# A change to a kernel

A Trainium2 kernel in Tile. Each change is traced through the code before it is run; then its result is given, and at the end why.

## The inputs

From the reference program:

~~~python
D_MODEL = 1024
BATCH = 1
SEQ = 1024
DEPTH = 2
CTX_LEN = 256
GRID_W = 64
BLOCK = 128
WINDOW = 128
ROPE_BASE = 10000.0
EPS = 1e-6
N_MOD = 6
D_FF = 4 * D_MODEL
A_HEADS = 4
A_HEAD_DIM = D_MODEL // 8
A_WIDTH = A_HEADS * A_HEAD_DIM
A_GATES = 4 * A_HEADS
B_HEADS = 8
B_KV_HEADS = 2
B_HEAD_DIM = D_MODEL // 16
B_WIDTH = B_HEADS * B_HEAD_DIM
B_KV_WIDTH = B_KV_HEADS * B_HEAD_DIM
AB_IN = 4 * A_WIDTH + A_GATES + B_WIDTH + 2 * B_KV_WIDTH
AB_OUT = A_WIDTH + B_WIDTH
C_HEADS = 8
C_KV_HEADS = 2
C_HEAD_DIM = D_MODEL // 8
C_WIDTH = C_HEADS * C_HEAD_DIM
C_KV_WIDTH = C_KV_HEADS * C_HEAD_DIM
C_IN = C_WIDTH + 2 * C_KV_WIDTH
kernel_name = 'hybrid_mlstm_swa_axial_gqa_dit'
_drawn_inputs = setup_inputs
def setup_inputs(seed: int = 0) -> dict:
    key = jax.random.key(seed)
    ks = jax.random.split(key, 24)
    n_even = (DEPTH + 1) // 2
    n_odd = DEPTH // 2
    f32 = jnp.float32
    nrm = lambda k, shape, scale: jax.random.normal(k, shape, f32) * scale
    gain = lambda k, shape: 1.0 + 0.05 * jax.random.normal(k, shape, f32)
    gate_b = jnp.concatenate([
        nrm(ks[9], (n_even, A_HEADS), 0.1),
        jax.random.uniform(ks[10], (n_even, A_HEADS), f32, 3.0, 6.0),
        nrm(ks[11], (n_even, A_HEADS), 0.1),
        jax.random.uniform(ks[12], (n_even, A_HEADS), f32, 3.0, 6.0)], axis=-1)
    return {
        'x': nrm(ks[0], (BATCH, SEQ, D_MODEL), 1.0),
        'c': nrm(ks[1], (BATCH, D_MODEL), 1.0),
        'ctx': nrm(ks[2], (BATCH, CTX_LEN, D_MODEL), 1.0),
        'c_ctx': nrm(ks[3], (D_MODEL,), 1.0),
        'ada_w': nrm(ks[4], (DEPTH, D_MODEL, N_MOD * D_MODEL), 0.5 * D_MODEL ** -0.5),
        'ada_b': nrm(ks[5], (DEPTH, N_MOD * D_MODEL), 0.02),
        'norm1_g': gain(ks[6], (DEPTH, D_MODEL)),
        'norm2_g': gain(ks[7], (DEPTH, D_MODEL)),
        'ab_w_in': nrm(ks[8], (n_even, D_MODEL, AB_IN), D_MODEL ** -0.5),
        'ab_gate_b': gate_b,
        'mlstm_norm_g': gain(ks[13], (n_even, A_WIDTH)),
        'swa_q_norm_g': gain(ks[14], (n_even, B_HEAD_DIM)),
        'swa_k_norm_g': gain(ks[15], (n_even, B_HEAD_DIM)),
        'swa_sink': nrm(ks[16], (n_even, B_HEADS), 0.5),
        'ab_w_out': nrm(ks[17], (n_even, AB_OUT, D_MODEL), AB_OUT ** -0.5),
        'c_w_in': nrm(ks[18], (n_odd, D_MODEL, C_IN), D_MODEL ** -0.5),
        'c_q_norm_g': gain(ks[19], (n_odd, C_HEAD_DIM)),
        'c_k_norm_g': gain(ks[20], (n_odd, C_HEAD_DIM)),
        'c_w_out': nrm(ks[21], (n_odd, C_WIDTH, D_MODEL), C_WIDTH ** -0.5),
        'mlp_w1': nrm(ks[22], (DEPTH, D_MODEL, D_FF), D_MODEL ** -0.5),
        'mlp_w2': nrm(ks[23], (DEPTH, D_FF, D_MODEL), D_FF ** -0.5),
    }
def setup_inputs(seed=0):
    import zlib
    import numpy as np
    out = dict(_drawn_inputs(seed))
    spreads = {}
    factors = {'norm1_g': 3.507,
     'mlstm_norm_g': 8.0,
     'swa_q_norm_g': 8.0,
     'swa_k_norm_g': 8.0,
     'swa_sink': 8.0,
     'c_q_norm_g': 8.0,
     'c_k_norm_g': 8.0}
    for name, (base, spread) in spreads.items():
        noise = np.random.default_rng([zlib.crc32(name.encode()), seed]).standard_normal(out[name].shape)
        drawn = base * np.exp(spread * noise) if base else spread * noise
        out[name] = __import__('jax').numpy.asarray(drawn.astype(out[name].dtype))
    for name, factor in factors.items():
        out[name] = (out[name] * factor).astype(out[name].dtype)
    return out
~~~

## The kernel

This version passes the check below. Parts that the changes do not touch are left out, as marked.

~~~python
from collections import deque
from itertools import chain
from contextlib import ExitStack, nullcontext
from types import SimpleNamespace
import concourse.bass as bass
import concourse.tile as tile
from concourse import mybir
from concourse._compat import with_exitstack
F32 = mybir.dt.float32
F32R = mybir.dt.float32r
BF16 = mybir.dt.bfloat16
AF = mybir.ActivationFunctionType
# ... lines 13 to 15 left out
DRAM = bass.MemoryType.DRAM
P = 128
D = 1024
ND = D // P
CTX = 256
LAT = 1024
T = CTX + LAT
NT = T // P
# ... lines 24 to 26 left out
LGS = [(256, 512, 0), (768, 512, 0)]
NFF = 4 * D // P
V_C = 0
V_AB = V_C + 16
V_N1 = V_AB + 96
# ... lines 32 to 57 left out
PG = 1024
H = PG // 2
NF = 8592
class Area:
    def __init__(self, big=None, base=0, end=None):
        self.big, self.at, self.end, self.tags = big, base, end, {}
    def place(self, tag, aps):
        self.tags[tag] = [list(aps), 0]
    def tile(self, shape, dtype, tag, name=None, bufs=1):
        n = 1
        for k in shape[1:]:
            n *= k
        if tag not in self.tags:
            self.place(tag, cuts(self.big, n, *(self.at + i * n for i in range(bufs))))
            self.at += n * bufs
            assert self.end is None or self.at <= self.end, (tag, self.at)
        t = self.tags[tag]
        ap = t[0][t[1] % len(t[0])][: shape[0], :n]
        t[1] += 1
        if len(shape) > 2:
            names = [f"d{i}" for i in range(len(shape) - 1)]
            ap = ap.rearrange(
                f"p ({' '.join(names)}) -> p {' '.join(names)}", **dict(zip(names[:-1], shape[1:-1]))
            )
        return ap
def cuts(big, n, *offs):
    return [big[:, o : o + n] for o in offs]
# ... lines 85 to 87 left out
    def tile(self, tag, name=None, shape=(P, 512)):
        b, i = self.tags[tag]
        self.tags[tag][1] += 1
        b = b[i % len(b)]
        return self.big[: shape[0], b * 512 : b * 512 + shape[1]]
class Kernel:
    def __init__(self, ctx, tc, a, out):
        self.ctx, self.tc, self.nc, self.a, self.out = ctx, tc, tc.nc, a, out
    def pool(self, ctx, name, **kw):
        kw.setdefault("bufs", 1)
        return ctx.enter_context(self.tc.tile_pool(name=name, reuse_waits="tile", **kw))
    def area(self, base, end=None):
        return Area(self.F, base, end)
    def banks(self, **tags):
        return Banks(self.psum, **tags)
    def arena(self):
        self.F = self.pool(self.ctx, "fp").tile([P, NF], F32, tag="F", name="F")
        self.px = self.pool(self.ctx, "px")
        self.ph = self.pool(self.ctx, "ph")
        wp = self.pool(self.ctx, "pw")
# ... lines 108 to 120 left out
    def consts(self):
# ... lines 122 to 129 left out
        self.asel2 = cp.tile([P, 2], F32, tag="asel2", name="asel2")
        nc.vector.tensor_tensor(self.asel2, self.asel[:, 0:2], self.asel[:, 2:4], op=ALU.add)
        self.ones = cp.tile([P, P], F32, tag="ones", name="ones")
        nc.vector.memset(self.ones, 1.0)
# ... lines 134 to 138 left out
        for name, v in (("eps", EPS), ("zero", 0.0), ("one", 1.0), ("q64", -0.5 * 4.1588830833596715), ("q128", -0.5 * 4.852030263919617)):
            t = cp.tile([P, 1], F32, tag="k" + name, name="k" + name)
            nc.vector.memset(t, v)
            self.kc[name] = t
        self.mod = [cp.tile([P, 48, 2], F32, tag=f"mod{l}", name=f"mod{l}") for l in range(2)]
        self.gs = {}
# ... lines 145 to 228 stand in the diff
        t = self.cp.tile([P, ND, 2], F32, tag=f"gs{layer}{which}", name=f"gs{layer}{which}")
        g = self.v((V_N1 if which == 1 else V_N2) + 8 * layer, 8)
        m = self.mod[layer][:, (i + 1) * 8 : (i + 2) * 8, :]
        for vv in range(1 if (layer, which) == (1, 2) else 2):
            nc.vector.scalar_tensor_tensor(t[:, :, vv], m[:, :, vv], 1.0, g, op0=ALU.add, op1=ALU.mult)
        self.gs[layer, which] = t
    def silu_c(self):
# ... lines 236 to 241 left out
        self.cs = cp.tile([P, ND, 32], F32, tag="cs", name="cs")
        nc.gpsimd.memset(self.cs, 0.0)
        nc.vector.tensor_tensor(
            self.cs[:, :, 0:2], c.rearrange("p (k v) -> p k v", v=2), e.rearrange("p (k v) -> p k v", v=2), op=ALU.mult
# ... lines 246 to 254 left out
    def norm_stats(self, g, tp, psp, pstag):
        nc = self.nc
        t0, n, vv = g
        acc = []
        for j in range(ND):
            s = tp.tile([P, 512], F32, tag="nt", name="nsq", bufs=self.nt_bufs)
            nc.scalar.activation(s[:, :n], self.x[j][:, t0 : t0 + n], AF.Square)
            eng = nc.gpsimd if j in (1, 5) else nc.vector
            while len(acc) > 1 - j % 2 and acc and (j % 2):
                eng.tensor_tensor(s[:, :n], s[:, :n], acc.pop()[:, :n], op=ALU.add)
                eng = nc.vector
            acc.append(s)
        return self.norm_rms(g, tp, psp.tile(pstag, "nps"), acc[0])
    def sum_steps(self, g, tp, ps, dst=None):
# ... lines 269 to 280 left out
    def keep_first(self, g, rs, layer, j, parts=True):
# ... lines 282 to 297 left out
    def norm_apply(self, g, rs, layer, which, tp, chunks=range(ND), three=True):
# ... lines 299 to 302 left out
    def apply_first(self, g, rs, layer, which, tp, j, three=True):
# ... lines 304 to 307 left out
        nc.vector.scalar_tensor_tensor(
            t, self.x[j][:, t0 : t0 + n], self.gs[layer, which][:, j, vv : vv + 1], rs[:, :n],
# ... lines 310 to 315 left out
    def apply_second(self, g, layer, which, j, t, three=True):
# ... lines 317 to 319 left out
        lo = self.hlo[:, j, t0 : t0 + n]
        if j % 2 and three:
            nc.gpsimd.tensor_tensor(lo, t, h.bitcast(F32), op=ALU.subtract)
        else:
            sh = self.shift_of(g, layer, which, j)
            nc.vector.scalar_tensor_tensor(lo, t, sh, h.bitcast(F32), op0=ALU.add, op1=ALU.subtract)
# ... lines 326 to 332 stand in the diff
        w.place("whi", [self.W[i][:, :PG] for i in slots])
        w.place("wlo", [self.W[i][:, PG:] for i in slots])
        return w
    def unit(self, wp, src, n=1024, eng=None, place=None):
        nc = self.nc
        if place:
            raw, hi, lo = place
        else:
            raw, hi, lo = (wp.tile([P, 1024], F32, tag=x) for x in ("raw", "whi", "wlo"))
        nc.sync.dma_start(raw[:, :n], src)
        self.split(hi[:, :n], lo[:, :n], raw[:, :n], eng or nc.gpsimd)
        return hi, lo
    def mm3(self, ps, pairs):
        nc = self.nc
        n = len(pairs)
        for i, ((sh, sl), (mh, ml)) in enumerate(pairs):
# ... lines 349 to 351 left out
    def proj(self, psp, tag, w, t0, n):
        hi, lo = w
        ps = psp.tile(tag, "pj")
# ... lines 355 to 405 left out
    def qk_norm(self, ps, t0, n, vv, tabs, g, hd, qscale, tp, ss):
        nc = self.nc
        st = self.qk_first(ps, t0, n, None if vv else tabs, hd, tp)
# ... lines 409 to 420 left out
    def mlp(self, layer, groups, save, begin, slots, filler=None, after=None):
        dr = self.pool(self.ctx, f"hd{layer}", space=DRAM)
        tile = lambda tag, n: [dr.tile([P, n], F32, tag=f"{tag}{layer}_{b}", name=f"{tag}{layer}_{b}") for b in range(NFF // 2)]
        hd = tile("hd", 9 * H), tile("hc", 2 * CTX) if len(groups) > 2 else None
        tp, queue = Area(), deque()
# ... lines 426 to 428 left out
    def mlp_hidden(self, layer, groups, hds, begin, slots, tp, feed, filler):
        nc, a = self.nc, self.a
        F, W = self.F, self.W
        ctx = groups[2:]
        c0, c1 = (slice(t0, t0 + n) for t0, n, _ in LGS)
        psp = self.banks(A=(0, 1, 2, 3, 4, 5), N=(7, 6) if ctx else (6, 7))
        parts = [W[i][:, o : o + PG] for i in slots[:5] for o in (PG, 0)]
        hd, hc = hds
        tp.place("raw", cuts(F, PG, 0, PG, 2 * PG))
        tp.place("op", parts)
# ... lines 439 to 446 stand in the diff
        x = self.x
        nat = lambda j, c: (self.hhi[:, j, c], self.hlo[:, j, c])
        J = range(4)
        B11, B21, B22, T3 = [nat(j, c0) for j in J], [nat(j + 4, c0) for j in J], [nat(j + 4, c1) for j in J], [nat(j, c1) for j in J]
        T1 = [(self.hid_places[j], self.hid_places[j + 4]) for j in J]
        T2, T4 = [], []
        def op(src):
            o = tp.tile([P, PG], F32R, tag="op")
            o = o[:, :H], o[:, H:]
            self.split(*o, src, nc.gpsimd)
            return o
        def raws(b):
            r = []
            for f in range(2):
                t = tp.tile([P, PG], F32, tag="raw")
# ... lines 462 to 464 left out
        def sums(b, A, w):
# ... lines 466 to 489 left out
        def prod(ps, w, B, first=True, last=True):
# ... lines 491 to 496 left out
        def bank(n=512):
            return psp.tile("A", "m1")[:, :n]
        def temp(n=512):
            return tp.tile([P, n], F32, tag="u")
        def finish(src, u, dst=None):
# ... lines 502 to 507 left out
        def direct(f, w, g, tag="uc", later=None):
            t0, n, _ = g
# ... lines 510 to 530 left out
        def row_sums(b, h11, h12, h22, eng=nc.vector):
# ... lines 532 to 564 left out
        def start():
# ... lines 566 to 568 left out
            todo = deque((b, x) for b in range(2) for x in r[b][2 * (1 - b) :])
# ... lines 570 to 580 left out
            S, held, k, drains = {}, deque(), [], deque()
            def one_left(n):
                while len(drains) > n:
                    drains.popleft()()
# ... lines 585 to 594 left out
            with self.tc.manual_schedule(engines={E.PE, E.DVE, E.Activation, E.Pool}):
# ... lines 596 to 606 left out
                for b in range(2):
                    for f in range(2):
# ... lines 609 to 614 left out
                        k.append(tp.tile([P, H], F32, tag="kept"))
# ... lines 616 to 624 left out
                steps = sums(2, S, R[2])
                turns = iter((4, 6, 1, 1) if ctx else (1, 1, 1, 1))
                for b in range(2):
                    for f in range(2):
# ... lines 629 to 633 left out
                        if held:
                            first_done()
                        one_left(int(not ctx))
                        drains.append(lambda ps=ps, b=b, f=f: second_done(ps, b, f))
                        one_left(int(bool(ctx)))
                        beside(next(turns))
                        if ctx and (b, f) in ((0, 1), (1, 0)):
                            next(steps)
                        elif not ctx and (b, f) == (0, 0):
                            next(steps)
                            next(steps)
                        elif not ctx and b:
                            for _ in range((4, 2)[f]):
                                next(steps)
                for g in ctx:
                    for f in range(4):
                        direct(f, A[f // 2][2 * (f % 2) : 2 * (f % 2) + 2], g, "kept", drains)
                        one_left(int(f < 3))
                        beside(1)
                        next(steps)
                one_left(0)
# ... lines 655 to 661 stand in the diff
                tp.place("raw", cuts(F, PG, 0, PG, 2 * PG, 6 * PG))
            for _ in steps:
                pass
            return S
        def pair(b, A, nxt):
            f0, f1 = 2 * b, 2 * b + 1
            def step():
                next(nxt, None)
            def fill(k):
                if filler and b > k:
                    next(filler(fp, psp, "N"), None)
            ps, t = bank(), temp()
            prod(ps, A["11"], B11)
            nc.scalar.activation(t, ps, AF.Copy)
# ... lines 676 to 735 left out
        def ahead():
# ... lines 737 to 741 left out
            eng = nc.gpsimd
# ... lines 743 to 762 left out
        def load(b):
            if b < NFF // 2 and b not in R:
                R[b] = raws(b)
        A = start()
# ... lines 767 to 769 left out
        for b in range(2, NFF // 2):
            B = {}
# ... lines 772 to 785 left out
    def mlp_feed(self, layer, hds, tp, queue):
# ... lines 787 to 789 left out
        L, R = slice(0, H), slice(H, PG)
        nb = NFF // 2
        kinds = ("14", "56", "27", "3", "C") if hc else ("14", "3", "27", "56")
        steps = [(k, b) for k in kinds for b in range({"3": nb // 2, "C": NFF}.get(k, nb))]
        ready = {}
        def load(t, src, behind=False):
            t = t if len(src.shape) == 2 else t.rearrange("p (k n) -> p k n", k=src.shape[1])
            with self.tc.issue_after(fd.mark.ins) if behind and hc else nullcontext():
                nc.sync.dma_start(t, src)
        def load_a(k):
# ... lines 800 to 804 left out
            w = [tp.tile([P, PG], F32, tag="raw")]
# ... lines 806 to 813 left out
            else:
                e = int(kind == "27")
                w.append(tp.tile([P, PG], F32, tag="raw")[:, :H])
# ... lines 817 to 822 left out
                t = None if b % 2 else tp.tile([P, H], F32, tag="bc")
# ... lines 824 to 834 left out
        def split_a(k, eng):
            kind, b = steps[k]
            w = ready.pop((k, "a"))
            x = w[0]
            tt = lambda o, p, q, how: eng.tensor_tensor(o, p, q, op=how)
            if kind == "14":
                tt(x[:, L], x[:, L], x[:, R], ALU.add)
            elif kind == "56":
                tt(x[:, R], x[:, R], x[:, L], ALU.subtract)
                tt(x[:, L], x[:, L], w[1], ALU.add)
            elif kind == "27":
                tt(x[:, L], x[:, L], x[:, R], ALU.subtract)
                tt(x[:, R], w[1], x[:, R], ALU.add)
            o = ready[k, "A"] = [tp.tile([P, PG], F32R, tag="op") for _ in "hl"]
            self.split(*o, x, eng)
        def split_b(k, eng):
            t = ready.pop((k, "b"))
            kind, b = steps[k]
            if kind == "C":
                if b % 2 == 0:
                    o = tp.tile([P, PG], F32R, tag="oc")
                    ready["oc"] = o[:, :H], o[:, H:]
                    self.split(*ready["oc"], t, nc.gpsimd)
# ... lines 858 to 864 stand in the diff
            load_a(k)
            load_b(k)
        def more():
            k = fd.next
            if k == len(steps):
                return
            while fd.at < len(steps):
                kind = steps[fd.at][0]
                if fd.at > k + (4 if not hc or kind in ("14", "56", "27") else 1 if "3" in (kind, steps[k][0]) else 2):
# ... lines 874 to 880 stand in the diff
            free = [self.ph.tile([P, ND * T], F32, tag=t, name=t + "raw") for t in ("hhi", "hlo")]
            tp.place("raw", cuts(free[0], PG, *(i * PG for i in range(10))))
            tp.place("b", cuts(free[1], PG, *(i * PG for i in range(6))))
            tp.place("y", cuts(free[1], H, *(6 * PG + i * H for i in range(8))))
        fd.load, fd.more, fd.prepare, fd.at, fd.next = load_both, more, prepare, 3, 3
        return fd
    def mlp_out(self, layer, groups, save, slots, tp, feed, queue, after):
        nc = self.nc
        F = self.F
        nb = NFF // 2
        bank = lambda i: self.psum[:, i * 512 : i * 512 + 512]
        psp = self.banks(A=(4, 1, 3))
        L, R = slice(0, H), slice(H, PG)
        c0, c1 = (slice(t0, t0 + n) for t0, n, _ in LGS)
        gates = self.mod[layer][:, 40:48, :]
        minus = F[:, 8 * PG + CTX : 8 * PG + CTX + ND]
        nc.vector.tensor_scalar(minus, gates[:, :, 0], -1.0, None, op0=ALU.mult)
# ... lines 898 to 914 left out
        def drain(base, uses, direct, now, done):
# ... lines 916 to 936 left out
        to = {
            1: ((*C11, 1), (*C22, 1)), 2: ((*C21, 1), (*C22, -1)), 3: ((*C12, 1), (*C22, 1)),
            4: ((*C11, 1), (*C21, 1)), 5: ((*C11, -1), (*C12, 1)), 6: ((*C22, 1),), 7: ((*C11, 1),),
        }
        plan = {"14": ((1, L, 0), (4, R, 4)), "56": ((5, L, 0), (6, R, 4)), "27": ((2, R, 0), (7, L, 4)), "3": ((3, L, 0), (3, R, 0))}
        if after:
            order, done = ("14", "56", "27", "3"), {}
        else:
            order, done = ("14", "3", "27", "56"), {2: (C21,), 5: (C11, C12), 6: (C22,)}
        side = None
        for stage, kind in enumerate(order):
            ns = nb // 2 if kind == "3" else nb
            final = stage == 3
            for b in range(ns):
# ... lines 951 to 956 left out
                elif not (final and not after and b == ns - 1):
                    A, B = queue.popleft()
                    if final and not after and b == ns - 2:
                        two = [(A, B), queue.popleft()]
# ... lines 961 to 963 left out
                for m, half, base, e, A, B in work:
# ... lines 965 to 968 left out
                    if last:
                        now = (C11, C21) if after and kind == "27" else ()
                        drain(base, to[m], final, now, done.get(m, ()))
# ... lines 972 to 988 left out
        for _ in side:
# ... lines 990 to 993 left out
        for f in range(NFF):
            A, B = queue.popleft()
# ... lines 996 to 1023 left out
    def norm_steps(self, g, layer, which, tp, ps, dst=None, gap=1, three=True):
        for s in self.sum_steps(g, tp, ps, dst):
            yield
        for _ in range(gap):
# ... lines 1028 to 1045 left out
    def gates(self, kp, cbt, psp, dr, gd):
        nc = self.nc
        ta, tb = self.slot(0, F32), self.slot(1, F32R)
# ... lines 1049 to 1052 left out
        mr = kp.tile([P, T], F32R, tag="mr", name="mr")
        ir = kp.tile([P, T], F32R, tag="ir", name="ir")
# ... lines 1055 to 1059 left out
        for i in range(4):
            R = (FW, BW)[i % 2]
# ... lines 1062 to 1094 left out
        heads = lambda x: x[:, 0:80].rearrange("p (h c) -> p h c", c=NT)
# ... lines 1096 to 1105 left out
        c0 = col[:, 2:3]
        nc.vector.tensor_tensor(row, row, self.ident, op=ALU.mult)
        nc.vector.tensor_reduce(c0, row, AX.X, ALU.add)
        nc.vector.scalar_tensor_tensor(m, b, c0, m, op0=ALU.add, op1=ALU.max)
# ... lines 1110 to 1129 left out
        cb = cbt.tile([P, 2, 4, NT], F32, tag="cb")
        tq = cbt.tile([P, 2, NT, 12], F32, tag="tq")
        ps = across(4)
        for d in range(2):
            nc.vector.tensor_copy(cb[:, d], ps[:, 64 * d : 64 * d + 40].rearrange("p (h c) -> p h c", h=4))
        ps = psp.tile("G", "tqps")
# ... lines 1136 to 1141 left out
    def mixer0(self):
        nc, a = self.nc, self.a
        cp = self.cp
        dr = self.pool(self.ctx, "dr0", space=DRAM)
        mixd = [dr.tile([P, T], F32, tag=f"m0_{k}", name=f"m0_{k}") for k in range(ND)]
        ud = [[dr.tile([P, T], F32, tag=f"u{h}{i}", name=f"u{h}{i}") for i in range(4)] for h in range(4)]
# ... lines 1148 to 1150 left out
        with ExitStack() as ctx:
            kp = self.pool(ctx, "kp", side="right")
            with ExitStack() as c2:
                sp = self.sp = self.pool(c2, "sp")
                small = Area(sp.tile([P, 640], F32, tag="small", name="small"))
                wp = self.weights_ring((0, 1), (0, PG))
                psp = self.banks(A=(0, 1), B=(2, 3), Q=(4,), S=(5,), G=(4,))
                tp = self.area(6 * PG, 8 * PG)
                tb = self.area(5 * PG + H, 6 * PG)
                gd = dr.tile([4, 4, T], F32, tag="gd", name="gd")
                tr = self.F[:, 8 * PG : 8 * PG + 2 * P].rearrange("p (d q) -> p d q", d=2)
                E = mybir.EngineType
                with self.tc.manual_schedule(engines={E.PE, E.DVE, E.Activation, E.Pool, E.SP}):
                    st, qs, uw = self.front(sp, kp, small, ud, gd)
                    nc.sync.dma_start(tr, a["tri"].rearrange("d p q -> p d q"))
# ... lines 1166 to 1171 stand in the diff
                self.gps = self.banks(A=(5, 6, 7))
                heads = [self.gather(wp, tb, ud, h, 0 if h else 5, {1: uw}) for h in range(4)]
                for _ in range(2):
                    next(heads[0])
                nc.vector.tensor_copy(idb, self.ident)
                selc = small.tile([P, 1], F32, tag="selc")
                for d in range(2):
                    for h in range(4):
                        k = d * 4 + h
                        r = 64 * d + h
                        nc.vector.tensor_tensor(
                            selc, self.ident[:, r : r + 1], self.ident[:, r + 32 : r + 33], op=ALU.add
                        )
# ... lines 1185 to 1191 stand in the diff
                    k = keep.tile(list(t.shape), F32, tag=f"k{len(kept)}")
                    nc.vector.tensor_copy(k, t)
                    kept.append(k)
            self.stage_weights()
            self.mlstm(mr, ir, *kept, tri, idb, sel, mixd, ud)
        hb = self.hb = self.pool(self.ctx, "hb", side="right").tile([P, 5 * H], F32R, tag="hb", name="hb")
        self.hid = Area()
        self.hid_places = cuts(self.hidA, H, 0, H, 2 * H) + cuts(hb, H, *(i * H for i in range(5)))
# ... lines 1200 to 1202 left out
        return self.out_proj0(mixd)
    def stage_weights(self):
        wp = self.pool(self.ctx, "pw2")
        self.W += [wp.tile([P, 2 * PG], F32R, tag=f"W{i}", name=f"W{i}") for i in range(2, 6)]
        self.hidA = wp.tile([P, 3 * H], F32R, tag="hidA", name="hidA")
    def front(self, sp, kp, small, ud, gd):
        nc, a, F, W = self.nc, self.a, self.F, self.W
        self.nrs_bufs, self.nt_bufs = 3, 5
        groups = dict(zip("ABC", TGS))
        x = self.x
        sl = [sp.tile([P, T], F32, tag=f"s{i}", name=f"s{i}f") for i in range(7)]
        ring = [t[:, :PG].rearrange("p (e n) -> p e n", e=2) for t in sl]
        own = [kp.tile([P, T], F32R, tag=t, name=t + "v")[:, :PG] for t in ("mr", "ir")]
        gs = self.gs[0, 1] = self.cp.tile([P, ND, 2], F32, tag="gs01", name="gs01")
        bank = lambda b: self.psum[:, b * 512 : b * 512 + 512]
        V, K = dict(zip("ABC", map(bank, (0, 1, 2)))), dict(zip("ABC", map(bank, (3, 5, 6))))
        mod = bank(7)
# ... lines 1220 to 1228 left out
        acc = F[:, 6 * PG : 6 * PG + H]
        temps = [F[:, 5 * PG + H : 6 * PG], F[:, 6 * PG + H : 7 * PG], small.big[:, P : P + H]]
        scaled, begun, left = {}, set(), {}
        tabs = F[:, :PG], F[:, PG : 2 * PG]
        places = {"A": CTX, "B": CTX + H, "C": 0}
        heads = {}
# ... lines 1235 to 1239 left out
        sums = {**dict(zip(("kA", "kB", "kC"), map(bank, (7, 4, 0)))), **dict(zip(("qC", "qA", "qB"), map(bank, (4, 0, 1))))}
        query = dict(zip("CAB", map(bank, (5, 6, 7))))
        unit = {"A": bank(2), "B": bank(3)}
        first = {"A": bank(4), "B": bank(1), "C": bank(2)}
        KH, KL, VV, qs = [], [], [], []
# ... lines 1245 to 1482 left out
        def query_low(gh):
            s, n, vv = cut(gh[0])
            h = int(gh[1])
            src, hi = heads[gh[0]]["t"][64 * h : 64 * h + 64, :], qs[h][64 * h : 64 * h + 64, s]
# ... lines 1487 to 1492 left out
        steps = {
# ... lines 1494 to 1513 left out
        def queries(psp, pr, qs):
            w = self.unit(self.wp0, a["win0"][U_QB + pr])
            qs += [self.slot(2 * (pr % 2) + h, F32R) for h in range(2)]
            for g in TGS:
# ... lines 1518 to 1520 left out
                s = slice(t0, t0 + n)
                for h in range(2):
                    src = t[64 * h : 64 * h + 64, :n]
                    hi = qs[h][64 * h : 64 * h + 64, s]
                    nc.scalar.activation(hi, src, AF.Copy)
                    nc.gpsimd.tensor_tensor(qs[h][64 - 64 * h : 128 - 64 * h, s], src, hi.bitcast(F32), op=ALU.subtract)
                yield
        return (KH, KL, VV, queries), qs, weights["U"][2:]
    def gather(self, wp, tb, ud, h, done=0, ready={}):
        nc, a = self.nc, self.a
        for i in range(done // 3, 4):
            w = ready.get(i) if done and i in ready else self.unit(wp, a["win0"][U_M + 4 * h + i])
            for t0, n, vv in TGS[done - 3 * i if 3 * i < done else 0 :]:
                ps = self.proj(self.gps, "A", w, t0, n)
                e = tb.tile([P, 512], F32, tag="ev")
                if i == 1:
                    nc.scalar.activation(e[:, :n], ps[:, :n], AF.Copy, scale=float(P) ** -0.5)
                elif i == 3:
                    nc.scalar.activation(e[:, :n], ps[:, :n], AF.Exp, scale=-1.0)
                else:
# ... lines 1541 to 1547 stand in the diff
        mixt = self.slot(6, F32)
        pts = [self.slot(7, F32R), sp.tile([P, T], F32R, tag="s6", name="ptl")]
        def scores(pr, qs, blk):
            kv = pr // 2
            ws = psp.tile("S", "sw", (P, 1536)).rearrange("p (b n) -> p b n", b=3)
# ... lines 1553 to 1556 left out
            nm = small.tile([P, 6, 2], F32, tag="nm", bufs=4)
            for h in range(2):
                q = qs[h][:, q0 : q0 + P]
                o = ws[:, 2, h * CTX : h * CTX + CTX]
                nc.tensor.matmul(o, q, KH[kv][:, 0:CTX], start=True, stop=False)
                nc.tensor.matmul(o, q, KL[kv][:, 0:CTX], start=False, stop=True)
# ... lines 1563 to 1592 left out
        def values(pr, blk, sc, chunks, mix):
            kv = pr // 2
            nk = len(chunks)
            pt = [x.rearrange("p (k q) -> p k q", q=256) for x in pts]
            for k0 in range(0, nk, 2):
                n = min(2, nk - k0)
                ps = psp.tile("B", "pT")
                for i in range(n):
                    for h in range(2):
                        o = i * 256 + h * P
                        nc.tensor.transpose(ps[:, o : o + P], sc[:, h, (k0 + i) * P : (k0 + i + 1) * P], self.ident)
                src = ps[:, : n * 256].rearrange("p (k q) -> p k q", q=256)
                self.split(pt[0][:, k0 : k0 + n, :], pt[1][:, k0 : k0 + n, :], src, nc.vector)
            ps = psp.tile("B", "o")
            for i, c in enumerate(chunks):
                v = VV[c // 5][:, c % 5, kv, :]
                nc.tensor.matmul(ps[:, :256], v, pt[0][:, i, :], start=i == 0, stop=False)
                nc.tensor.matmul(ps[:, :256], v, pt[1][:, i, :], start=False, stop=i == nk - 1)
# ... lines 1611 to 1617 stand in the diff
        def finish(pr, blk, sc, chunks, mix):
# ... lines 1619 to 1639 stand in the diff
            if pr == 3:
                tb.place("ev", cuts(self.F, H, 5 * PG, 0, H))
# ... lines 1642 to 1649 stand in the diff
                while done < total * (pr * NT + blk + 1) // (4 * NT):
                    done += 1
                    if done % 2 or next(fill, 0) == 0:
                        next(rest, None)
            for _ in fill:
                pass
            qs = nxt
        for _ in rest:
            pass
        finish(*pend)
        for g in gates:
            pass
        return g
    def mlstm(self, mr, ir, cb, tq, tri, idb, sel, mixd, ud):
        nc, a = self.nc, self.a
        GR = ((2, 4), (6, 4), (0, 2))
        E = P + 1
        order = [list(range(NT)), [1, 0] + list(range(NT - 1, 1, -1))]
        wp = self.weights_ring((0, 1, 2, 3), (0, PG, 2 * PG))
        scr, scr2 = (self.ph.tile([P, ND * T], F32, tag=x, name=x + "s") for x in ("hhi", "hlo"))
# ... lines 1670 to 1681 left out
        tp = self.area(3 * PG, NF - 320)
        psp = self.banks(A=(0, 1), T=(2,), S=(3,), W=(4,), C=(5,), N=(6, 7))
        kts.append(tp.tile([P, NT, P], F32, tag="kt", name="kt"))
# ... lines 1685 to 1687 left out
            ps = psp.tile("T", "ml_t")
# ... lines 1689 to 1720 left out
        def outputs(h, q, k, gi):
            C, vt = Cs[h % 2], vts[h % 2]
            c0, n = GR[gi]
# ... lines 1724 to 1783 left out
            ps = psp.tile("T", "hT")
# ... lines 1785 to 1811 left out
                    ps = psp.tile("A", "wo")
# ... lines 1813 to 1821 left out
        st = states(0)
        qk = next(st)
        fill = window_out()
# ... lines 1825 to 1827 left out
        for _ in range(NT - 1):
# ... lines 1829 to 1840 left out
        psp.tags.update(self.banks(W=(4, 1)).tags)
# ... lines 1842 to 1849 left out
    def out_tile(self, psp, w, mv, i, g, late=False):
        t0, n, vv = g
        ps = psp.tile("A", "op")
        for k in range(4):
            self.out_mm(ps[:, :n], w[k], i, mv[k], k == 0, k == 3)
        done = lambda: self.residual(0, 16, i, t0, n, vv, ps)
# ... lines 1856 to 1863 left out
        a, wp = self.a, self.weights_ring((4, 5, 0, 1), (PG, 2 * PG, 0, 0))
# ... lines 1865 to 1870 left out
    def mixer1(self, xd, side):
        nc, a = self.nc, self.a
        NH, NKV, QT = 8, 2, 256
        dr = self.pool(self.ctx, "dr1", space=DRAM)
        mixd = [dr.tile([P, LAT], F32, tag=f"m1_{h}", name=f"m1_{h}") for h in range(NH)]
        psp = self.banks(A=(0, 5, 6, 7, 1, 2), Q=(3, 4))
        wk, wv = self.wk, self.wv
        KL = [[self.hid_places[4 * s + 2 * kv : 4 * s + 2 * kv + 2] for kv in range(NKV)] for s in range(2)]
# ... lines 1879 to 1889 left out
        kp = [self.area(3 * PG + 5 * H * kv, 3 * PG + 5 * H * (kv + 1)) for kv in range(NKV)]
# ... lines 1891 to 1920 left out
                ps = psp.tile("A", "vps")
# ... lines 1922 to 1935 left out
        for _ in range(ND):
# ... lines 1937 to 1941 left out
        for _ in side:
# ... lines 1943 to 1961 left out
        wp = self.weights_ring((4, 5), (0,))
# ... lines 1963 to 1972 left out
        sp = self.area(NF - 16, NF)
        qs, units = {}, {}
# ... lines 1975 to 1984 left out
            A = psp.tile("A", "pj")
# ... lines 1986 to 2040 left out
            u.acc = aw.tile([P, QT], F32, tag="acc")
# ... lines 2042 to 2090 left out
        def split_mix(t0, j, m, eng=nc.vector):
            self.split(self.hhi[:, j, t0 : t0 + 512], self.hlo[:, j, t0 : t0 + 512], m, eng)
        raw = [self.F[:, i * PG : i * PG + PG] for i in (0, 0, 1, 0)]
# ... lines 2094 to 2096 left out
        heads = {}
# ... lines 2098 to 2151 left out
        psp = self.banks(A=(0,), O=(1,), S=(3, 4, 5, 6, 7))
        ACC, S = (self.psum[:, b * 512 : e * 512] for b, e in ((2, 3), (3, 8)))
        us = {}
        fill = iter(())
# ... lines 2156 to 2199 left out
        wp = self.weights_ring((0, 1, 2, 3, 5, 4), (2 * PG, 0, PG))
        psp = self.banks(A=(1, 2, 0), B=(7, 6))
# ... lines 2202 to 2210 left out
        for g in LGS:
# ... lines 2212 to 2218 left out
            sums = self.sum_steps(g, self.nt, rs, (self.save, 0))
# ... lines 2220 to 2233 left out
    def out_proj0(self, mixd):
        nc, a = self.nc, self.a
        psp = self.banks(A=range(6), B=(7, 6))
# ... lines 2237 to 2247 left out
        for (t0, n, vv), place in zip(TGS[1:], places):
            mv[t0] = []
            for k in range(4):
                m = mp.tile([P, 512], F32, tag="mixr", bufs=4)
                nc.sync.dma_start(m[:, :n], mixd[k][:, t0 : t0 + n])
                mv[t0].append([x[:, :n] for x in place[2 * k : 2 * k + 2]])
                self.split(*mv[t0][k], m[:, :n], nc.gpsimd)
        c1, ctx = TGS[1:]
        rs = psp.tile("B", "nps")
        sums = self.sum_steps(c1, self.nt, rs, (self.save, 0))
        for i in range(ND):
            self.out_tile(psp, self.wout, mv[c1[0]], i, c1)
            s = next(sums)
        done = []
        tile = lambda i: done.append(self.out_tile(psp, self.wout, mv[ctx[0]], i, ctx, late=True))
        return SimpleNamespace(
            rs=rs, rms=lambda: self.norm_rms(c1, None, rs, s),
            tiles=[(lambda i=i: tile(i), lambda i=i: done[i]()) for i in range(ND)],
            ctx=self.norm_steps(ctx, 0, 2, self.nt, self.psum[:, 7 * 512 :], (self.save, 0), 0),
        )
def pack(inp):
    import numpy as np
    f = {k: np.asarray(v) for k, v in inp.items()}
    a = {}
    a["x"] = np.ascontiguousarray(
# ... lines 2273 to 2279 stand in the diff
    two = lambda g: np.concatenate([g, g])
    gb = np.zeros(P, np.float32)
    gbi = f["ab_gate_b"][0]
    for i, grp in enumerate((0, 2, 1, 3)):
# ... lines 2284 to 2286 left out
    vec = [
        np.stack([cols(f["c"][0]), cols(f["c_ctx"])], -1).reshape(P, 16),
# ... lines 2289 to 2292 left out
        cols(two(sqg)), cols(two(swp(sqg))), cols(two(skg)), cols(two(swp(skg))),
        cols(cqg), cols(swp(cqg)), cols(ckg), cols(swp(ckg)),
        np.broadcast_to(f["swa_sink"][0][None, :], (P, 8)),
        gb[:, None],
    ]
    a["vec"] = np.ascontiguousarray(np.concatenate(vec, 1))
    assert a["vec"].shape == (P, NV) and a["vec"].dtype == np.float32
# ... lines 2300 to 2338 left out
    r = np.arange(P)
    a["asel"] = np.stack([(r % 64 == 32 * u + v) for u in range(2) for v in range(2)], 1).astype(np.float32)
    a["ident"] = np.eye(P, dtype=np.float32)
    return a
@with_exitstack
def body(ctx: ExitStack, tc: tile.TileContext, a, out):
# ... lines 2345 to 2350 left out
    dr = k.pool(ctx, "dr", space=DRAM)
    xd = dr.tile([P, ND, LAT], F32, tag="xd", name="xd")
    saves = [dr.tile([P, ND, T], F32, tag=f"xs{l}", name=f"xs{l}") for l in range(2)]
    k.save = saves[0]
    k.open_x()
    nt = k.area(5 * PG, NF)
    k.nt = nt
    begin = k.mixer0()
# ... lines 2359 to 2367 stand in the diff
        if g == TGS[0]:
            for which in (1, 2):
                k.make_gs(1, which)
        return k.norm_steps(g, 1, 1, nt, psp.tile("A", "nps"), None if vv else (xd, CTX), gap, g != TGS[1])
# ... lines 2372 to 2376 left out
def kernel(**inputs):
    import numpy as np
    import concourse.bacc as bacc
    from concourse.bass_utils import run_bass_kernel_spmd
# ... lines 2381 to 2383 left out
    for name, v in packed.items():
        arrays[f"in_{name}"] = v
        a[name] = nc.dram_tensor(f"in_{name}", v.shape, mybir.dt.from_np(v.dtype), kind="ExternalInput").ap()
# ... lines 2387 to 2392 left out
~~~

## The check

Each version is built for the chip and then run in the instruction-level simulator with its race detector on. The run must end, and the outputs must be finite and agree with the reference within bounds. A version can fail by a data race, a semaphore race, a deadlock, NaN or inf, wrong values, a read of memory that it has not written, or a refusal by the build. The simulator fills memory that was never written with NaN and refuses most reads of bytes that still belong to an earlier tile. Tile gives a tile its slot at its first write; tiles of one tag take their slots in the order in which the code first writes them, while other ready work may be reordered; a deadlock over slots is found when the kernel is built.

## Change 1, to the kernel above

~~~diff
--- before.py
+++ after.py
@@ -145,84 +145,53 @@
         nc.scalar.preload_act_table_set("natural_log_exp_and_others")
     def v(self, i, n=1):
         return self.vec[:, i : i + n]
-    def ada_sums(self, layer, block, streams, tp, psp, tag, sums=None, marks=(3, 7), behind=None):
-        nc, a = self.nc, self.a
-        if sums:
-            acc = [[t] for t in sums]
-        else:
-            sums = [psp.tile(t, "adacc") for t in "XY"[:streams]]
-            acc = [[tp.tile([P, n], F32, tag=f"acc{v}") for _ in range(512 // n)] for v, n in enumerate((512, 256)[:streams])]
-        for k in range(ND):
-            w = tp.tile([P, 512], F32, tag="raw")
-            with self.tc.issue_after(behind.ins) if behind else nullcontext():
-                nc.sync.dma_start(w, a["ada_w"][layer, k * P : (k + 1) * P, block * 512 : block * 512 + 512])
-            for v in range(streams):
-                c = self.cs[:, k, v : v + 1]
-                if k == 0:
-                    nc.vector.tensor_scalar(sums[v], w, c, None, op0=ALU.mult)
-                elif k < ND - 1:
-                    nc.vector.scalar_tensor_tensor(sums[v], w, c, sums[v], op0=ALU.mult, op1=ALU.add)
-                else:
-                    n = 512 // len(acc[v])
-                    for i, t in enumerate(acc[v]):
-                        x = slice(i * n, i * n + n)
-                        nc.vector.scalar_tensor_tensor(t, w[:, x], c, sums[v][:, x], op0=ALU.mult, op1=ALU.add)
-            if k in marks:
+    def ada_load(self, w, layer, c, k0):
+        o = (c - 16) * P if layer == 0 else (32 + c) * P
+        n = w.shape[1]
+        self.nc.sync.dma_start(w, self.a["ada_t"][o : o + P, k0 : k0 + n])
+    def ada_sum(self, layer, c, v, w, cond, first, out):
+        m = self.mod[layer][:, c, v : v + 1]
+        init = self.v(V_AB + layer * 48 + c) if first else m
+        self.nc.vector.tensor_tensor_reduce(out, w, cond, 1.0, init, op0=ALU.mult, op1=ALU.add, accum_out=m)
+    def ada_rows(self, tiles, conds, ring, out, pace):
+        load = lambda lc: (*lc, w := ring.tile([P, PG], F32, tag="raw"), self.ada_load(w, *lc, 0))
+        todo = iter(tiles)
+        held = deque(load(lc) for lc, _ in zip(todo, range(2)))
+        yield
+        while held:
+            layer, c, w, _ = held.popleft()
+            for v, cond in enumerate(conds):
+                for h in (slice(0, H), slice(H, PG)):
+                    with pace():
+                        self.ada_sum(layer, c, v, w[:, h], cond[:, h], h.start == 0, out)
+                    yield
+            held += [load(lc) for lc, _ in zip(todo, range(1))]
+    def ada_late(self, crow, two, one, ring, banks, out):
+        nc = self.nc
+        def fill(bank, v, h):
+            t = ring.tile([P, H], F32, tag="raw")
+            nc.sync.dma_start(t, crow[v : v + 1, h * H : h * H + H].to_broadcast([P, H]))
+            nc.scalar.activation(bank, t, AF.Copy)
+        def load(layer, c, h):
+            w = ring.tile([P, H], F32, tag="raw")
+            self.ada_load(w, layer, c, h * H)
+            return w
+        for h in range(2):
+            for v in range(2):
+                fill(banks[v], v, h)
+            for n, lc in enumerate(two):
+                w = load(*lc, h)
+                for v in range(2):
+                    self.ada_sum(*lc, v, w, banks[v], h == 0, out)
+                if n % 3 == 2:
+                    yield
+        fill(banks[0], 0, 0)
+        fill(banks[1], 0, 1)
+        for n, lc in enumerate(one):
+            for h in range(2):
+                self.ada_sum(*lc, 0, load(*lc, h), banks[h], h == 0, out)
+            if n % 2:
                 yield
-        pt = psp.tile(tag, "adapt")
-        for v in range(streams):
-            n = 4 // len(acc[v])
-            for i in range(4):
-                o = 8 * v + 2 * i
-                t = acc[v][i // n][:, i % n * P : i % n * P + P]
-                nc.tensor.matmul(pt[:, o : o + 2], t, self.ones[:, 0:2], start=True, stop=True)
-        c0 = block * 4
-        for v in range(streams):
-            nc.vector.tensor_tensor(
-                self.mod[layer][:, c0 : c0 + 4, v], pt[:, 8 * v : 8 * v + 8].rearrange("p (i e) -> p i e", e=2)[:, :, 0],
-                self.v(V_AB + layer * 48 + c0, 4), op=ALU.add,
-            )
-    def ada_pieces(self, pieces, *args, behind=None, **kw):
-        for layer, block, streams, marks in pieces:
-            yield from self.ada_sums(layer, block, streams, *args, marks=marks, behind=behind, **kw)
-            behind = None
-        yield
-    def ada_quarter(self, q, tp, psp):
-        nc, a = self.nc, self.a
-        acc = tp.tile([P, 512], F32, tag="adaacc")
-        for kk in range(2):
-            ps = psp.tile("D", "adaps")
-            for e in range(2):
-                w = tp.tile([P, 2, 2, 256], F32, tag="raw")
-                k0 = 4 * kk + 2 * e
-                src = a["ada_w"][0, k0 * P : (k0 + 2) * P, 0:2048].rearrange("(k p) (b n) -> p k b n", p=P, b=2)
-                for b in range(2):
-                    nc.sync.dma_start(w[:, :, b, :], src[:, :, b, q * 256 : q * 256 + 256])
-                for i in range(2):
-                    c = 2 * e + i
-                    nc.tensor.matmul(
-                        ps[32 * c : 32 * c + 32, :], self.cs[:, k0 + i, :], w[:, i, :, :].rearrange("p b n -> p (b n)"),
-                        start=True, stop=True, tile_position=(0, 32 * c),
-                    )
-            if kk == 0:
-                nc.scalar.activation(acc, ps, AF.Copy)
-            else:
-                nc.vector.tensor_tensor(acc, ps, acc, op=ALU.add)
-        pt = psp.tile("D", "adapt")
-        for i in range(4):
-            nc.tensor.matmul(pt[:, 2 * i : 2 * i + 2], acc[:, i * P : (i + 1) * P], self.asel2, start=True, stop=True)
-        j = slice(2 * q, 2 * q + 2)
-        bc = lambda t: t.unsqueeze(2).to_broadcast([P, 2, 2])
-        ab = self.v(V_AB, 16).rearrange("p (b i) -> p b i", b=2)[:, :, j]
-        nc.vector.tensor_tensor(
-            self.mod[0][:, :16, :].rearrange("p (b i) v -> p b i v", b=2)[:, :, j, :],
-            pt[:, :8].rearrange("p (b i v) -> p b i v", b=2, v=2),
-            ab.unsqueeze(3).to_broadcast([P, 2, 2, 2]), op=ALU.add,
-        )
-        nc.vector.scalar_tensor_tensor(
-            self.gs[0, 1][:, j, :], self.mod[0][:, 8 + 2 * q : 10 + 2 * q, :], 1.0, bc(self.v(V_N1 + 2 * q, 2)),
-            op0=ALU.add, op1=ALU.mult,
-        )
     def make_gs(self, layer, which):
         nc = self.nc
         i = 0 if which == 1 else 3
@@ -326,7 +295,7 @@
     def split(self, hi, lo, src, eng):
         nc = self.nc
         nc.scalar.activation(hi, src, AF.Copy)
-        eng.tensor_tensor(lo, src, hi.bitcast(F32), op=ALU.subtract)
+        return eng.tensor_tensor(lo, src, hi.bitcast(F32), op=ALU.subtract)
     def weights_ring(self, slots, raws):
         w = self.wr = Area()
         w.place("raw", cuts(self.F, PG, *raws))
@@ -439,8 +408,7 @@
         tp.place("s", cuts(F, H, 5 * PG))
         kept, rest = (cuts(F, H, *(o + i * H for i in range(n))) for o, n in ((3 * PG, 4), (7 * PG, 2)))
         fp = Area()
-        fp.place("raw", cuts(F, H, 5 * PG + H, 6 * PG) + (rest[1:] if ctx else []))
-        fp.place("acc0", cuts(F, H, 6 * PG + H))
+        fp.place("raw", cuts(F, H, 5 * PG + H, 6 * PG, 6 * PG + H) + (rest[1:] if ctx else []))
         tp.place("kept", kept)
         tp.place("u", rest)
         tp.place("uc", cuts(F, CTX, 8 * PG))
@@ -655,7 +623,6 @@
                 beside(99)
             spare = [self.slot(i, F32) for i in (3, 7)]
             tp.place("u", kept + rest[: 1 if ctx else 2] + [c for t in spare for c in cuts(t, H, 0, H)])
-            fp.place("acc1", [t[:, PG : PG + CTX] for t in spare])
             psp.tags["A"] = [[4, 5, 6, 0, 1, 2, 3] if ctx else list(range(8)), 0]
             psp.tags["N"] = [[7], 0]
             if not ctx:
@@ -858,7 +825,7 @@
                 o = [x[:, b % 2 * CTX : b % 2 * CTX + CTX] for x in ready["oc"]]
             else:
                 o = [tp.tile([P, PG], F32R, tag="op") for _ in "hl"]
-                self.split(*o, t, eng)
+                fd.behind = self.split(*o, t, eng)
             queue.append((ready.pop((k, "A")), o))
         fd = SimpleNamespace(load_a=load_a, load_b=load_b, split_a=split_a, split_b=split_b)
         def load_both(k):
@@ -874,7 +841,8 @@
                     break
                 load_both(fd.at)
                 fd.at += 1
-            split_a(k, nc.vector)
+            with self.tc.issue_after(fd.behind.ins):
+                split_a(k, nc.vector)
             split_b(k, nc.vector)
             fd.next = k + 1
         def prepare():
@@ -1166,6 +1134,13 @@
                     nc.vector.tensor_copy(tri, tr)
                     band = self.area(8 * PG, NF).tile([P, 3 * P], F32, tag="band")
                     nc.sync.dma_start(band, a["band"])
+                self.crow = dr.tile([2, D], F32, tag="crow", name="crow")
+                with self.tc.issue_after(self.fronted.ins):
+                    for v in range(2):
+                        nc.sync.dma_start(self.crow[v].rearrange("(k p) -> p k", p=P), self.cs[:, :, v])
+                    conds = [kp.tile([P, T], F32, tag=t, name=t + "c")[:, :PG] for t in ("mr", "ir")]
+                    for v, t in enumerate(conds):
+                        nc.sync.dma_start(t, self.crow[v : v + 1, :].to_broadcast([P, D]))
                 self.wp0, self.tp0, self.qt_bufs = wp, tp, 1
                 wp.place("raw", cuts(self.F, PG, 2 * PG))
                 tb.place("ev", cuts(self.F, H, 5 * PG))
@@ -1185,7 +1160,7 @@
                         for i in range(2):
                             nc.vector.tensor_scalar(sel[:, i, k : k + 1], selc, (-1.0, 1.0)[i], None, op0=ALU.mult)
                 self.gps = psp
-                mr, ir, cb, tq = self.swa(sp, small, tb, psp, wp, mixd, heads, st, qs, band, self.gates(kp, small, psp, dr, gd))
+                mr, ir, cb, tq = self.swa(sp, small, tb, psp, wp, mixd, heads, st, qs, band, conds, self.gates(kp, small, psp, dr, gd))
                 keep = self.area(NF - 320)
                 kept = []
                 for t in (cb, tq):
@@ -1541,7 +1516,7 @@
                     nc.scalar.activation(e[:, :n], ps[:, :n], AF.Copy)
                 nc.sync.dma_start(ud[h][i][:, t0 : t0 + n], e[:, :n])
                 yield
-    def swa(self, sp, small, tb, psp, wp, mixd, heads, st, qs, band, gates):
+    def swa(self, sp, small, tb, psp, wp, mixd, heads, st, qs, band, conds, gates):
         nc, a = self.nc, self.a
         KH, KL, VV, queries = st
         scs = [self.slot(4 + i, F32).rearrange("p (h n) -> p h n", h=2) for i in range(2)]
@@ -1611,7 +1586,7 @@
             ob = small.tile([P, 256], F32, tag="ob")
             nc.scalar.activation(ob[0:64], ps[64:128, :256], AF.Copy)
             for h in range(2):
-                nc.vector.tensor_tensor(
+                paced[0] = nc.vector.tensor_tensor(
                     mix[64 * h : 64 * h + 64, blk * P : blk * P + P],
                     ps[0:64, h * P : h * P + P], ob[0:64, h * P : h * P + P], op=ALU.add,
                 )
@@ -1619,21 +1594,15 @@
             values(pr, blk, sc, chunks, mix)
             if blk == NT - 1:
                 nc.sync.dma_start(mixd[4 + pr], mix)
-        def rest():
-            F = self.F
-            sums = [tb.tile([P, 512], F32, tag="adaacc"), F[:, 4 * PG + H : 5 * PG]]
-            ad = Area()
-            ad.place("raw", cuts(F, H, 3 * PG, 3 * PG + H, 4 * PG))
-            ada = self.ada_pieces([(0, b, 2, (1, 3, 5, 7)) for b in range(4, 10)], ad, psp, "A", sums=sums, behind=self.fronted)
-            for i, s in enumerate(s for h in heads for s in h):
-                yield
-                if i % 5 in (0, 2, 3):
-                    next(ada, None)
-                    yield
-            yield from ada
+        ring = Area()
+        ring.place("raw", cuts(self.F, PG, 3 * PG, 4 * PG))
+        ada = self.ada_rows(
+            [(0, c) for c in range(16, 40)], conds, ring, self.F[:, 5 * PG + H : 6 * PG], lambda: self.tc.issue_after(paced[0].ins)
+        )
+        rest = chain(*heads)
+        paced = [self.fronted]
         pend = g = None
-        rest = rest()
-        total, done, left = 3 * 3 + 48 - 7 + 25, 0, 0
+        total, done, left = 3 * 3 + 48 - 7, 0, 0
         for pr in range(4):
             nxt = []
             fill = queries(psp, pr + 1, nxt) if pr < 3 else iter(())
@@ -1642,8 +1611,12 @@
             mix = mixt
             for blk in range(NT):
                 s = scores(pr, qs, blk)
+                for _ in range(2):
+                    next(ada, None)
                 if pend:
                     finish(*pend)
+                for _ in range(2):
+                    next(ada, None)
                 if pr == 3:
                     g = next(gates, g)
                 pend = (pr, blk, *s, mix)
@@ -2273,7 +2246,9 @@
         np.concatenate([f["ctx"][0], f["x"][0]], 0).T.reshape(ND, P, T).transpose(1, 0, 2)
     )
     cols = lambda v: np.asarray(v).reshape(-1, P).T
-    a["ada_w"] = f["ada_w"]
+    w = f["ada_w"]
+    a["ada_w"] = np.ascontiguousarray(w[:1, :, :2048])
+    a["ada_t"] = np.ascontiguousarray(np.concatenate([w[0, :, 2048:].T, w[1].T]))
     swp = lambda g: np.roll(g, len(g) // 2)
     cqg, ckg = f["c_q_norm_g"][0], f["c_k_norm_g"][0]
     sqg, skg = f["swa_q_norm_g"][0], f["swa_k_norm_g"][0]
@@ -2359,9 +2334,9 @@
     steps = []
     def filler(tp, psp, tag):
         if not steps:
-            pieces = [(0, b, 2, (2, 5, 7)) for b in (10, 11)]
-            pieces += [(1, b, 2, (2, 5, 7)) if b < 4 else (1, b, 1, (3, 7)) for b in range(12)]
-            steps.append(k.ada_pieces(pieces, tp, psp, tag))
+            two = [(0, c) for c in range(40, 48)] + [(1, c) for c in range(16)]
+            banks = [psp.tile(t, "adac") for t in "XY"]
+            steps.append(k.ada_late(k.crow, two, [(1, c) for c in range(16, 48)], tp, banks, psp.tile(tag, "adao")))
         return steps[0]
     def to_mixer1(g, psp, gap):
         t0, n, vv = g
~~~

### Trace

1. The diff, hunk by hunk.
 - `ada_sums`, `ada_pieces` and `ada_quarter` go. `ada_load`, `ada_sum`, `ada_rows` and `ada_late` come, writing `self.mod[layer][:, c, v]` one [P,1] at a time.
 - `split` returns its second instruction.
 - `mlp_hidden`: `fp` "raw" gains `6 * PG + H`; tags "acc0" and "acc1" go.
 - `mlp_feed`: `fd.behind` is set in `split_b`, and `split_a` runs under `issue_after`.
 - `mixer0`: new DRAM tile `crow` [2, D], and `conds` in `kp` tags "mr" and "ir".
 - `swa`: `conds` is passed, `paced[0]` is set in `values`, a 2-slot ring of F at 3·PG and 4·PG is made, four `next(ada, None)` are called per block, and `total` drops by 25.
 - `pack`: `ada_w` is trimmed, `ada_t` is added.
 - `body`: `filler` builds `ada_late` with banks X and Y and an out bank from `tag`.

2. Layout of `ada_t`. It is `w[0, :, 2048:].T` (4096 rows) over `w[1].T` (6144 rows), 1024 columns each. `ada_load` uses `(c - 16) * P` for layer 0: c=16 gives row 0, c=47 gives 3968. For layer 1, `(32 + c) * P`: c=0 gives 4096, c=47 gives 10112, and 10112+128 = 10240 is the end. Indices are right. `ada_w` keeps columns 0 to 2047 of layer 0, the range that the removed `ada_quarter` read as `0:2048`. Front's own code for c 0 to 15 is left out.

3. `crow` and `conds`. `self.crow[v].rearrange("(k p) -> p k", p=P)` stores `cs[:, :, v]`, so element k·128+p is the silu value of input k·128+p, matching the columns of `ada_t`. The broadcast loads read `crow` through Tile's tracked dependency, which orders DMA to DMA by completion. Do the "mr" and "ir" slots clash? `front` takes them as `own`, then `conds`, then `gates`. The order of first writes is own, conds, mr/ir, because `next(gates, g)` only runs when `pr == 3`. At four nexts a block, `ada_rows` needs at most 1 + 24·4 = 97 nexts plus its end, which falls in pr=2, so `conds` has its last reader before `gates` starts. Whether `uw` lies in `own` is in left-out lines; a late reader there would delay the loads of `conds`, with nothing in print making that reader depend on them.

4. Operands of `ada_sum`. In `swa`, w, cond and out are F32 SBUF tensors of H columns, all starting at partition 0. So the quadrant hang that the Trainium skill's VectorE page describes does not arise. In `ada_late`, w is SBUF, the condition is one PSUM bank, and out is PSUM F32: one PSUM tensor input, which the skill's PSUM page allows. The second half has `init = m` and `accum_out=m`; the pointer is loaded by the instruction whose accumulator output lands there afterwards, and successive calls are tracked by Tile. The builder's signature for `tensor_tensor_reduce` is not printed.

5. F regions in `swa`. Ring slots are 3·PG to 5·PG, and out is 5·PG+H to 6·PG. "ev" sits at 5·PG to 5·PG+H, and at pr=3 also at 0 and H; `wp` raw is at 2·PG. No overlap shows. The removed code used the same 3·PG to 5·PG range and `tb`'s first allocation at 5·PG+H.

6. Now `ada_rows` by hand, with `tiles` = (0,16) to (0,39), 24 pairs. Does every pair get loaded? The line is
`held = deque(load(lc) for lc, _ in zip(todo, range(2)))`
with `todo = iter(tiles)` as the first argument. `zip` draws from `todo` first, then from the range.
 - Draw 1: (0,16) with 0, loaded into slot 3·PG.
 - Draw 2: (0,17) with 1, loaded into 4·PG.
 - Draw 3: `todo` hands over (0,18), then `range(2)` is exhausted. `zip` stops and (0,18) is discarded.

7. First trip: pop c=16, four sums (v=0,1, halves 0 and 1), then `held += [load(lc) for lc, _ in zip(todo, range(1))]`. `todo` gives (0,19) with 0; on the second draw it gives (0,20), the range ends, and (0,20) is discarded. Second trip: pop 17, load 21, lose 22. A middle trip: pop 25, load 29, lose 30. Near the end: load 39, then `todo` itself is exhausted and nothing is lost. Processed columns: 16, 17, 19, 21, … 39. Dropped: 18, 20, 22, … 38, eleven columns, for both v. The `while held` loop then ends normally, so neither build nor schedule stalls on this.

8. Does anything else write those columns? `ada_late` is given `(0, c) for c in range(40, 48)` and layer 1 columns. Front's matrix `ada_w` now holds only columns 0 to 2047, that is c 0 to 15. The deleted `[(0, b, 2, ...) for b in range(4, 10)]` was the writer of 16 to 39. So `mod[0][:, 18, :]` and the other ten have no printed writer.

9. Who reads them? `out_tile` calls `self.residual(0, 16, i, ...)`, whose base 16 and index i=2 point at column 18 as the gate. `make_gs` for layer 0, which=2 has i=3 and reads `self.mod[layer][:, 32:40, :]`, including 32, 34, 36 and 38. `mod0` is a fresh tile of the constants pool, tag `mod0`, with only those columns unwritten, so the reads find fill. The simulator fills such bytes with NaN, and the product `(m + 1) * g` or gate times residual carries NaN into x and the output.

10. Remaining places, briefly. `fd.behind` is read in `more` from step 3 on; `fd.at, fd.next = 3, 3` implies that steps 0 to 2 went through `split_b`, though that call is left out. Kind "C" leaves `fd.behind` at an older instruction, which remains a backward edge, so no cycle. In `values`, `paced[0]` is an item store in a closure list assigned before the loop runs. `ada_late` draws `two` and `one` with plain `for` loops, so nothing is lost there: 24 tiles over two halves, then 32. The placing of tags X and Y is left out, but banks live across yields were already used that way by the removed code.

11. Weighing. The dropped columns follow from Python alone and occur on every schedule. No build refusal or cycle is visible before them. The columns are never written, so the values read are the NaN fill; the symptom is expected to be NaN on the way to the outputs, with an explicit report of an unwritten read as the second possibility. Forecast: failure by NaN.

Verdict before the run: it produces NaN or inf (chance of passing: 3 in 100).

### Result

The version read memory that it had not written, or went out of bounds.

~~~text
RuntimeError: Attempt to read data for sbuf tensor mod0_82 (id: 17) accessed memory that's partially uninitialized
~~~

## Trying a fix

Steps 6 to 8 of the trace found it: the message's `mod0_82` is the tile `mod0`, left partially uninitialized at the eleven columns that both `zip(todo, ...)` calls in `ada_rows` discard. The range must be drawn first; no other printed `zip` consumes a shared iterator.

~~~diff
--- before.py
+++ after.py
@@ -157,5 +157,5 @@
         load = lambda lc: (*lc, w := ring.tile([P, PG], F32, tag="raw"), self.ada_load(w, *lc, 0))
         todo = iter(tiles)
-        held = deque(load(lc) for lc, _ in zip(todo, range(2)))
+        held = deque(load(lc) for _, lc in zip(range(2), todo))
         yield
         while held:
@@ -166,5 +166,5 @@
                         self.ada_sum(layer, c, v, w[:, h], cond[:, h], h.start == 0, out)
                     yield
-            held += [load(lc) for lc, _ in zip(todo, range(1))]
+            held += [load(lc) for _, lc in zip(range(1), todo)]
     def ada_late(self, crow, two, one, ring, banks, out):
         nc = self.nc
~~~

An exhausted range now stops `zip` before `todo` is touched, so all of columns 16 to 39 are summed. That takes 97 yields; at four calls a block the generator ends within `pr == 2`, before `gates` takes the slots of `conds`. Each ring slot is reloaded only after its four sums. The remaining risk is a second fault in `ada_late` or in the banks X and Y, whose placing is left out. Chance of passing: 83 in 100.

The patched version passed the check.

The run confirms the two reordered `zip` calls: with every tile loaded and summed, the check passes; the patched version was not run on a chip. The patch cures the fault, adds no order and gives up no part of the change; the two lines were only run together. Drawing the range first is one cure, not the only one: `islice` on `todo` would also take no element too many (not run). Of the forecast's two concerns, only the placing of the banks X and Y rested on left-out lines, since `ada_late` is printed; no fault showed in either.

## Why change 1 failed

The deciding rule is Python's: `zip` draws from its arguments left to right and throws away what it has drawn when a later one is exhausted. The check then refuses most reads of unwritten bytes. Before the change, `ada_pieces` walked its list of blocks with a plain `for`, which loses nothing. A chip would be harmed: in the eleven columns the modulation would be whatever bytes SBUF held there (not run).

The trace in hindsight. The trace had the cause right and the symptom wrong. Steps 6 to 8 decided it and hold. Step 9 is false in "carries NaN into x and the output": the simulator refused the read itself. Step 11 is false in "failure by NaN", since it placed the unwritten read second. Step 9's claim that `residual` reads column 18 rests on a left-out body. Step 3 counted all 24 tiles; with the 13 that step 7 leaves, the generator yields 53 times and ends in `pr == 1`, so its conclusion about `gates` still holds. Step 3's doubt about `uw`, step 4's about the unprinted signature and step 10's about `fd.behind` gave no fault in the patched version, which keeps those lines.

To carry over. When code takes a few elements at a time by `zip` over a shared iterator and a shorter iterable, check which argument is drawn first and list the elements lost. When the lost elements would have caused the only writes to part of a tile, expect this simulator, in most cases, to refuse the first read of those bytes.
